# A change to a kernel

A Trainium2 kernel in Tile. Each change is traced through the code before it is run; then its result is given, and at the end why.

## The inputs

From the reference program:

~~~python
D_MODEL = 2048
BATCH = 1
SEQ = 256
DEPTH = 1
DEC_BATCH = 8
DEC_SEQ = 8
PAST_LEN = 2048
PAGE_SIZE = 128
D_SSM = D_MODEL // 2
SSM_GROUP = 16
N_SSM_GROUPS = D_SSM // SSM_GROUP
SSM_STATE = 64
D_CONV = D_MODEL // 2
CONV_WIDTH = 31
D_IN_PROJ = D_SSM + 2 * D_CONV + 2 * D_MODEL
N_EXPERT_GROUPS = 4
EXPERTS_PER_GROUP = 8
N_EXPERTS = N_EXPERT_GROUPS * EXPERTS_PER_GROUP
TOP_K_IN_GROUP = 2
D_EXPERT = D_MODEL // 8
ALPHA = (2 * DEPTH) ** 0.25
BETA = (8 * DEPTH) ** -0.25
LN_EPS = 1e-5
ADA_CHUNKS = 6
kernel_name = "gated_s5_conformer_hmoe_decoder_step"
_first_inputs = setup_inputs
_narrow_inputs = setup_inputs
~~~

The reference program's inputs, by name, type and shape:

~~~text
x_prompt: float32 [1, 256, 2048]
x_sample: float32 [8, 8, 2048]
c_prompt: float32 [1, 2048]
c_sample: float32 [8, 2048]
state_ssm_re: float32 [1, 8, 64, 64]
state_ssm_im: float32 [1, 8, 64, 64]
state_conv: float32 [1, 8, 30, 1024]
w_ada: float32 [1, 2048, 12288]
b_ada: float32 [1, 12288]
w_in: float32 [1, 2048, 7168]
ssm_a_re: float32 [1, 64, 64]
ssm_a_im: float32 [1, 64, 64]
ssm_log_dt: float32 [1, 64]
ssm_b_re: float32 [1, 64, 64, 16]
ssm_b_im: float32 [1, 64, 64, 16]
ssm_c_re: float32 [1, 64, 16, 64]
ssm_c_im: float32 [1, 64, 16, 64]
ssm_d: float32 [1, 1024]
w_s5_val: float32 [1, 1024, 2048]
w_s5_gate: float32 [1, 1024, 2048]
conv_w: float32 [1, 31, 1024]
conv_b: float32 [1, 1024]
conv_ln_g: float32 [1, 1024]
conv_ln_b: float32 [1, 1024]
w_conv_pw: float32 [1, 1024, 2048]
w_out: float32 [1, 2048, 2048]
ln1_g: float32 [1, 2048]
ln1_b: float32 [1, 2048]
moe_w_group: float32 [1, 2048, 4]
moe_b_group: float32 [1, 4]
moe_w_router: float32 [1, 2048, 32]
moe_b_router: float32 [1, 32]
moe_w_up: float32 [1, 32, 2048, 256]
moe_w_gate: float32 [1, 32, 2048, 256]
moe_w_down: float32 [1, 32, 256, 2048]
ln2_g: float32 [1, 2048]
ln2_b: float32 [1, 2048]
~~~

## The kernel

This version passes the check below. Parts that the changes do not touch are left out, as marked.

~~~python
import contextlib
import itertools
import math
import numpy as np
import concourse.bass as bass
import concourse.tile as tile
from concourse import mybir
F32 = mybir.dt.float32
F32R = mybir.dt.float32r
BF = mybir.dt.bfloat16
I32 = mybir.dt.int32
AF = mybir.ActivationFunctionType
OP = mybir.AluOpType
AX = mybir.AxisListType.X
PSUM = bass.MemoryType.PSUM
DRAM = bass.MemoryType.DRAM
D = 2048
KT = D // 128
SEQ = 256
NB = 8
TS = 8
T = SEQ + NB * TS
NS = 1 + NB
# ... lines 24 to 36 left out
TOK = ((0, 128), (128, 128), (256, 64))
# ... lines 38 to 60 left out
GROUPS, TILES, RARE = [], [], []
GBASE = [0] * NE
for _r in ORDER:
    GBASE[_r] = len(GROUPS)
    for _i, _k in enumerate(TILES_OF[_r]):
        if _i >= len(ALWAYS[_r]):
            RARE.append(len(TILES))
        TILES.append((_r, _k, len(GROUPS), 32 * (len(GROUPS) - GBASE[_r])))
# ... lines 69 to 72 left out
for _i, (_r, _k, _, _) in enumerate(TILES):
    if _i in RARE or _k == 4 or _r in FINS:
        continue
    if not PACKS or PACKS[-1][1] + 32 * _k > 128:
        PACKS.append([[], 0])
    assert PACKS[-1][1] % (32 * _k) == 0
    PACKS[-1][0].append((_i, PACKS[-1][1]))
    PACKS[-1][1] += 32 * _k
for _i, (_p, _) in enumerate(PACKS):
    for _t, _s in _p:
        PACK[_t] = _i, _s, _t == _p[-1][0]
C_ID, C_TAU, C_N = 0, 128, 192
R_TRI, R_IO, R_EI, R_31E, R_RG, R_G32, R_SEL = 0, 128, 256, 257, 289, 389, 489
R_SEQ = R_SEL + 8
R_CAP = R_SEQ + 3 * NS
R_N = R_CAP + NE
E_S1, E_S2, E_SEL, E_EI, E_GB, E_TK, E_RW, E_COL = 0, 32, 96, 160, 161, 162, 166, 168
E_N = E_COL + 4 * NT
def constants():
# ... lines 92 to 100 left out
    r[:, R_RG:R_RG + NG] = [k for k, _ in GROUPS]
    r[:, R_G32:R_G32 + NG] = [32 * g for _, g in GROUPS]
# ... lines 103 to 105 left out
    for i in range(2):
        r[:, R_SEQ + NS * i] = 1
    r[p[:64], R_SEQ + 2 * NS + 1 + p[:64] // TS] = 1
# ... lines 109 to 119 left out
    for t, (_, ng, g0, _) in enumerate(TILES):
        e[:, E_COL + t:E_N:NT] = g0 + np.arange(4) % ng
    return c, r, e
def bc(ap, shape):
    return ap.to_broadcast(shape)
def build(tc, A, O):
    nc = tc.nc
    V, S, GP, PE, SY = nc.vector, nc.scalar, nc.gpsimd, nc.tensor, nc.sync
    opened = []
    def pool(**k):
        cm = tc.tile_pool(**k)
        p = cm.__enter__()
        opened.append(cm)
# ... lines 133 to 136 left out
    _, dr = pool(name="dr", bufs=1, space=DRAM)
    _, pp = pool(name="pp", bufs=1, space=PSUM)
    _, p0 = pool(name="p0", bufs=1)
    cmr1, pr1 = pool(name="pr1", bufs=1, side="right")
    cmr2, pr2 = pool(name="pr2", bufs=1, side="right")
    cma, pa = pool(name="pa", bufs=1)
    def acc():
        return pp.tile([128, 512], F32, name="acc", tag="acc", bufs=4)
    def s5p(name="s5p"):
        return pp.tile([128, 512], F32, name=name, tag="s5p", bufs=2)
    def tpp(name="tpp"):
        return pp.tile([128, 512], F32, name=name, tag="tpp", bufs=1)
    def stg(name="stg", shape=(128, T), dt=F32):
        return pa.tile(list(shape), dt, name=name, tag="stg", bufs=7)
    def mm(out, l, r, a, b, skip=True):
        return PE.matmul(out, lhsT=l, rhs=r, start=a, stop=b, skip_group_check=skip)
    tt, ts, stt = V.tensor_tensor, V.tensor_scalar, V.scalar_tensor_tensor
    gt = GP.tensor_tensor
    kc = p0.tile([128, C_N], F32, name="kc")
    S.dma_start(out=kc, in_=A["kc"])
    ident = kc[:, C_ID:C_ID + 128]
    tau = kc[:, C_TAU:C_TAU + 64]
    ones = p0.tile([128, 128], F32, name="ones")
    GP.memset(ones, 1.0)
    ada = p0.tile([128, 96, NS], F32, name="ada", tag="ada")
# ... lines 162 to 167 stand in the diff
    xT_d = dr.tile([KT, 128, T], F32, name="xT_d")
    up_d = dr.tile([8, 128, PW], F32, name="up_d")
    gt_d = dr.tile([32, 128, T], F32, name="gt_d")
    B_d = dr.tile([2, 8, 128, 256], F32R, name="B_d")
    u_d = dr.tile([2, 8, 128, T], F32R, name="u_d")
    us_d = dr.tile([8, 128, T], F32, name="us_d")
    e_d = dr.tile([94, DS], F32, name="e_d")
    w_ada = A["w_ada"][0].rearrange("(k p) m -> p k m", p=128)
    w_in = A["w_in"][0].rearrange("(k p) m -> p k m", p=128)
    w_val = A["w_s5_val"][0].rearrange("(k p) m -> p k m", p=128)
    w_gat = A["w_s5_gate"][0].rearrange("(k p) m -> p k m", p=128)
    w_pw = A["w_conv_pw"][0].rearrange("(k p) m -> p k m", p=128)
# ... lines 180 to 197 stand in the diff
    PE.transpose(ps[:, 0:128], cN[:, 0:128], ident)
    PE.transpose(ps[:, 128:144], cN[:KT, 128:256], ident[:KT, :KT])
    V.tensor_copy(scT[:, :, 1:NS].rearrange("p k b -> p b k"), ps[:, 0:128].rearrange("p (b k) -> p b k", b=NB))
    V.tensor_copy(scT[:, :, 0], ps[:, 128:144])
    def bias_rows():
        bn = stg("bn")
        S.dma_start(out=bn[:96, :128], in_=A["b_ada"][0].rearrange("(k p) -> k p", p=128))
        ps = tpp()
        PE.transpose(ps[:, :96], bn[:96, :128], ident[:96, :96])
# ... lines 207 to 248 stand in the diff
        root = S.activation(tmp, v, AF.Sqrt)
        V.reciprocal(y, tmp)
        tt(tmp, y, y, op=OP.mult)
        tt(tmp, tmp, v, op=OP.mult)
        ts(tmp, tmp, -0.5, 1.5, op0=OP.mult, op1=OP.add)
        tt(y, y, tmp, op=OP.mult)
        return root
    xnT = [pr2.tile([128, 8, T], F32, name=f"xnT{h}", tag=("Y0", "Y1")[h]) for h in range(2)]
    sdb = p0.tile([128, T], F32, name="sdb", tag="sdb")
    def ln0():
        st = stg("st")
        mv = stg("mv")
        for i, (t0, n) in enumerate(TOK):
            for c in range(4):
                V.bn_stats(st[:n, 24 * i + 6 * c:24 * i + 6 * c + 6], xt[i][:n, 512 * c:512 * c + 512])
            V.bn_aggr(mv[:n, 2 * i:2 * i + 2], st[:n, 24 * i:24 * i + 24].rearrange("p (c s) -> p c s", s=6))
            rstd_(mv[:n, 2 * i + 1:2 * i + 2], mv[:n, 16 + i:17 + i], mv[:n, 8 + i:9 + i])
            ts(xt[i][:n], xt[i][:n], mv[:n, 2 * i:2 * i + 1], mv[:n, 8 + i:9 + i], op0=OP.subtract, op1=OP.mult)
# ... lines 267 to 269 left out
        for k in range(KT):
            ps = s5p()
            for i, (t0, n) in enumerate(TOK):
                PE.transpose(ps[:, t0:t0 + n], xt[i][:n, 128 * k:128 * k + 128], ident[:n, :n])
            S.copy(xnT[k // 8][:, k % 8, :], ps[:, :T])
            yield
        ps = tpp()
        for i, (t0, n) in enumerate(TOK):
            mm(ps[:, t0:t0 + n], bc(mv[:n, 24 + i:25 + i], [n, 128]), ident[:n, :n], True, True)
        V.tensor_copy(sdb, ps[:, :T])
        yield
    h_hi = pa.tile([128, KT, T], F32R, name="h_hi", tag="H0")
    h_lo = pa.tile([128, KT, T], F32R, name="h_lo", tag="H1")
    def modulate(out, src, gain, shift):
        ts(out[:, :SEQ], src[:, :SEQ], gain[:, 0:1], shift[:, 0:1], op0=OP.mult, op1=OP.add)
        o, s = (a[:, SEQ:T].rearrange("p (b t) -> p b t", b=NB) for a in (out, src))
        tt(o, s, bc(gain[:, 1:NS, None], [128, NB, TS]), op=OP.mult)
        tt(o, o, bc(shift[:, 1:NS, None], [128, NB, TS]), op=OP.add)
    def make_h(k):
        h = stg("h")[:, :T]
        modulate(h, xnT[k // 8][:, k % 8, :], ada[:, 16 + k, :], ada[:, k, :])
        S.copy(h_hi[:, k, :], h)
# ... lines 292 to 305 left out
        tt(out, out, c.bitcast(F32), op=OP.mult)
    def s5_setup():
        misc = pa.tile([128, 1280], F32, name="misc", tag="us")
        pr, vn, h0s = misc[:, 0:130], misc[:, 256:384], misc[:, 512:1024]
        GP.dma_start(out=pr[0:32, :128], in_=A["ssm_a_re"][0].rearrange("(q h) p -> q (h p)", h=2))
        GP.dma_start(out=pr[32:64, :128], in_=A["ssm_a_im"][0].rearrange("(q h) p -> q (h p)", h=2))
        GP.dma_start(out=pr[64:96, 128:130], in_=A["ssm_log_dt"][0].rearrange("(q h) -> q h", h=2))
        V.tensor_copy(pr[64:96, :128].rearrange("q (h p) -> q h p", h=2), bc(pr[64:96, 128:130, None], [32, 2, 64]))
        ps = tpp()
        PE.transpose(ps[:, :96], pr[:96, :128], ident[:96, :96])
        are, aim, ldt = sp[:, 0, :], sp[:, 1, :], sp[:, 2, :]
        V.tensor_copy(sp[:, 0:3, :], ps[:, :96].rearrange("p (a q) -> p a q", a=3))
        w = pa.tile([128, 16, 32], F32, name="w5", tag="mk")
# ... lines 319 to 322 left out
        tt(w[4], dt_, are, op=OP.mult)
        exp_(mag, w[4], w[2], w[3], wi)
        tt(phi, dt_, aim, op=OP.mult)
# ... lines 326 to 328 left out
        tt(w[5], phi, ph.bitcast(F32), op=OP.subtract)
        cos = pr1.tile([128, NQ, 64], F32, name="cos", tag="ta")
        sin = pr1.tile([128, NQ, 64], F32, name="sin", tag="tb")
        a = pr2.tile([128, NQ, 64], F32, name="ta_", tag="Wa")
        b = pr2.tile([128, NQ, 64], F32, name="tb_", tag="Wb")
        n = pr2.tile([128, NQ, 64], F32, name="tn_", tag="S")
        tb = bc(tau[:, None, :], [128, NQ, 64])
        tt(a, bc(ph.bitcast(F32)[:, :, None], [128, NQ, 64]), tb, op=OP.mult)
        yield 2400
        tt(b, bc(w[5][:, :, None], [128, NQ, 64]), tb, op=OP.mult)
        yield 2200
        tt(n, a, b, op=OP.add)
# ... lines 341 to 350 left out
        tt(a, a, b, op=OP.add)
# ... lines 352 to 366 left out
        tt(den, are, are, op=OP.mult)
        tt(t1, aim, aim, op=OP.mult)
        tt(den, den, t1, op=OP.add)
        V.reciprocal(den, den)
        tt(kre, abr, are, op=OP.mult)
        tt(t1, abi, aim, op=OP.mult)
        tt(kre, kre, t1, op=OP.add)
        tt(kre, kre, den, op=OP.mult)
        tt(kim, abi, are, op=OP.mult)
        tt(t1, abr, aim, op=OP.mult)
        tt(kim, kim, t1, op=OP.subtract)
        tt(kim, kim, den, op=OP.mult)
# ... lines 379 to 385 left out
        tt(bb, bN, kr, op=OP.mult)
        tt(t2, bN, ki, op=OP.mult)
# ... lines 388 to 410 left out
        cN = pr2.tile([128, 2, 8, 2, 64], F32, name="cN", tag="Wa")
        for r, nm in enumerate(("ssm_c_re", "ssm_c_im")):
            GP.dma_start(out=cN[:, r, :, 0, :], in_=A[nm][0].rearrange("(f g) k p -> (g k) f p", f=8))
        yield 0
        V.tensor_copy(cN[:, :, :, 1, :], cN[:, :, :, 0, :])
# ... lines 416 to 418 left out
        for r in range(2):
            for f4 in range(2):
                ps = tpp()
                for i in range(4):
                    PE.transpose(ps[:, 128 * i:128 * i + 128], cN[:, r, 4 * f4 + i].rearrange("p d k -> p (d k)"), ident)
                pv = ps.rearrange("p (j h k) -> p j h k", j=16, h=2)
                for h in range(2):
                    hs = slice(64 * h, 64 * h + 64)
# ... lines 427 to 429 left out
        for i, nm in enumerate(("ssm_d", "conv_b", "conv_ln_g", "conv_ln_b")):
            GP.dma_start(out=vn[8 * i:8 * i + 8, :128], in_=A[nm][0].rearrange("(k p) -> k p", p=128))
        for i, nm in enumerate(("ln1_g", "ln1_b")):
            GP.dma_start(out=vn[32 + 16 * i:48 + 16 * i, :128], in_=A[nm][0].rearrange("(k p) -> k p", p=128))
        ps = tpp()
        PE.transpose(ps[:, :64], vn[:64, :128], ident[:64, :64])
        V.tensor_copy(vT, ps[:, :64])
        cwn = pr2.tile([32, DS], F32, name="cwn", tag="Wb")
        GP.dma_start(out=cwn[:CW], in_=A["conv_w"][0])
        ps = tpp()
        pick = ident[:CW, 0:32].rearrange("p (r s) -> p s r", s=4)
# ... lines 441 to 448 left out
        V.tensor_reduce(oneh, ident.rearrange("p (a c) -> p c a", a=4), axis=AX, op=OP.add)
        yield 700
        h0 = p0.tile([128, 2, NB, NQ], F32, name="h0", tag="h0")
        cst["h0"] = h0
        for r, nm in enumerate(("state_ssm_re", "state_ssm_im")):
            v = A[nm][0].rearrange("b (q h) p -> (b q) (h p)", h=2)
# ... lines 455 to 457 left out
        ps = tpp()
        for i in range(4):
            PE.transpose(ps[:, 128 * i:128 * i + 128], h0s[:, 128 * i:128 * i + 128], ident)
        V.tensor_copy(h0.rearrange("p r b q -> p (r b q)"), ps)
        yield 500
    def split(raw_ap, n):
        hi = pa.tile([128, 1024], F32R, name="whi", tag="whi", bufs=2)
        lo = pa.tile([128, 1024], F32R, name="wlo", tag="wlo", bufs=2)
        with tc.high_priority(offset=100):
            S.copy(hi[:, :n], raw_ap)
# ... lines 468 to 473 left out
    def gemm(wv, c0, nk, xh, xl, evac):
        pss = []
        def load(k0):
            raw = raw_tile()
            SY.dma_start(out=raw.rearrange("p (k m) -> p k m", k=4), in_=wv[:, k0:k0 + 4, c0:c0 + 256])
            return split(raw, 1024)
        def prod(k0, hi, lo):
            if not pss:
                pss.extend(acc() for _ in range(2))
            for k4 in range(4):
                k = k0 + k4
# ... lines 485 to 490 left out
        for k0 in range(0, nk, 4):
            yield load, prod, k0
    class Side:
        def __init__(self, *g):
            self.g, self.debt = list(g), 0.0
        def give(self, ns):
            self.debt += ns
            while self.g and self.debt > 0:
                c = next(self.g[0], None)
                if c is None:
                    self.g.pop(0)
                else:
                    self.debt -= c
            if not self.g:
                self.debt = 0.0
        def flush(self):
            self.give(1e12)
    hh = (lambda k: h_hi[:, k, :]), (lambda k: h_lo[:, k, :])
    first = [acc() for _ in range(4)] + [s5p() for _ in range(2)]
    def k_outer(k):
        make_h(k)
        raw = raw_tile()
        SY.dma_start(out=raw[:, :768], in_=w_in[:, k, 0:768])
        hi, lo = split(raw[:, :768], 768)
        for m in range(6):
# ... lines 516 to 527 stand in the diff
                setup.give(800)
            else:
# ... lines 530 to 535 stand in the diff
    def ev_us(j, ps):
        uf = stg("uf")[:, :T]
        uh, ul = stg("uh", (128, T), F32R), stg("ul", (128, T), F32R)
        S.copy(uf, ps)
        S.dma_start(out=us_d[j], in_=uf)
        S.copy(uh, ps)
        tt(ul, ps, uh.bitcast(F32), op=OP.subtract)
        for x, part in enumerate((uh, ul)):
            sp_ = GP.dma_start(out=u_d[x, j], in_=part)
        if j == 7:
            with tc.issue_after(sp_.ins):
                for h in range(2):
                    GP.dma_start(out=xT_d[8 * h:8 * h + 8].rearrange("k p t -> p k t"), in_=xnT[h])
                GP.dma_start(out=O["conv_s"][0, :, 0:CW - 1 - TS], in_=A["state_conv"][0, :, TS:CW - 1])
    for m in range(6):
        ev_us(m, first[m][:, :T])
    uca, pds, later = {}, {}, []
    sc = A["state_conv"][0].rearrange("(i b) t c -> (b t) i c", i=2)
    def ev_ua(j, ps):
        c = j - 8
        uca[c] = stg("uca")
        S.copy(uca[c][:, :T], ps)
        pd = pds[c] = pr2.tile([128, PW], F32, name="pd", tag="pd", bufs=2)
        GP.dma_start(out=pd[:4 * (CW - 1), 32:288].rearrange("p (i c) -> p i c", i=2), in_=sc[:, :, 128 * c:128 * c + 128])
    def ev_ub(j, ps):
        c = j - 16
        s = stg("ucb")
# ... lines 563 to 565 left out
        def tail():
            ps_ = pd[:, PS:PS + NB * PB].rearrange("p (b t) -> p b t", b=NB)
            tp = tpp()
            for i in range(2):
                PE.transpose(tp[:, 120 * i:120 * i + 120], pd[:120, 32 + 128 * i:160 + 128 * i], ident[:120, :120])
            S.copy(ps_[:, :, 0:CW - 1], tp[:, :240].rearrange("p (b t) -> p b t", b=NB))
            S.copy(ps_[:, :, CW - 1:], a[:, SEQ:T].rearrange("p (b t) -> p b t", b=NB))
            S.copy(pd[:, CW - 1:PS], a[:, :SEQ])
# ... lines 574 to 576 left out
            tp = tpp()
            PE.transpose(tp[:94, :128], a[:, 226:320], ident)
            e = stg("uce")
            V.tensor_copy(e[:94, :128], tp[:94, :128])
            GP.dma_start(out=e_d[:, 128 * c:128 * c + 128], in_=e[:94, :128])
        later.append(tail)
    def ev_g(j, ps):
        s = stg("gt")
        S.activation(s[:, :T], ps, AF.Sigmoid)
        S.dma_start(out=gt_d[j - 24], in_=s[:, :T])
    y_hl = {}
    spare = {}
    def s5():
        cos, sin, Cl, h0 = (cst[k] for k in ("cos", "sin", "Cl", "h0"))
        mag, cm, sm = sp[:, 3, :], sp[:, 4, :], sp[:, 5, :]
        fp = p0.tile([128, 2, NQ], F32, name="fp")
        def load(ft):
            Bs = pr2.tile([128, 4, 2, 128], F32R, name="Bs", tag="Bq", bufs=1)
            us = pa.tile([128, 4, T], F32R, name="us", tag="us")
            for q in range(4):
                rows = slice(32 * q, 32 * q + 32)
# ... lines 598 to 603 left out
        spare["T"] = pr2.tile([128, 1920], F32, name="s5T", tag="T")
        spare["S"] = pr2.tile([128, 2048], F32, name="s5S", tag="S")
        tA, tB = (spare[k][:, :1280].rearrange("p (s q t) -> p s q t", s=5, q=4) for k in "TS")
        y_hl["hi"] = pr2.tile([128, 8, T], F32R, name="y_hi", tag="Y0")
        y_hl["lo"] = pr2.tile([128, 8, T], F32R, name="y_lo", tag="Y1")
        for b in range(4):
            q0 = 8 * b
            W = (pr2.tile([128, 5, 8, 64], F32, name="Wre", tag="Wa"),
                 pr2.tile([128, 5, 8, 64], F32, name="Wim", tag="Wb"))
            mk = pa.tile([128, 8, 64], F32, name="mk", tag="mk")
            V.tensor_copy(mk, bc(mag[:, q0:q0 + 8, None], [128, 8, 64]))
            V.memset(mk[:, :, 0:1], 0.0)
            yield 1600
            def tab(x, w, qs):
                if w == 0:
                    return bc(x[:, None, qs, :], [128, 4, 4, 64])
                return bc(x[:, qs, None, 0:TS], [128, 4, NB, TS])
# ... lines 621 to 624 left out
            for f in range(2):
                ft = 2 * b + f
                Bs, us = stack
                for j in range(4):
                    for r in range(2):
                        ps = s5p()
                        mm(ps[:, :T], Bs[:, j, r, :], us[:, j, :], True, True)
                        S.copy(W[r][:, :, 4 * f + j, :], ps[:, :T].rearrange("p (s t) -> p s t", s=5))
                if ft < 7:
                    stack = load(ft + 1)
                qs = slice(q0 + 4 * f, q0 + 4 * f + 4)
# ... lines 636 to 668 left out
            for r in range(2):
                ws = W[r][:, 4].rearrange("p q (s t) -> p q s t", s=NB)
                tv = t3[:, r, :64].rearrange("p (q s) -> p q s", q=8)
# ... lines 672 to 677 left out
            for f in range(2):
# ... lines 679 to 704 left out
                S.copy(y_hl["hi"][:, ft, :], yg[:, :T])
                tt(y_hl["lo"][:, ft, :], yg[:, :T], y_hl["hi"][:, ft, :].bitcast(F32), op=OP.subtract)
                yield 900
        for r, (np_, ns_) in enumerate((("re_p", "re_s"), ("im_p", "im_s"))):
            tp = tpp()
            e = stg("fe")
            PE.transpose(tp[:32, :128], fp[:, r, :], ident)
            V.tensor_copy(e[:32, :128], tp[:32, :128])
            GP.dma_start(out=O[np_][0, 0].rearrange("(q h) p -> q (h p)", h=2), in_=e[:32, :128])
            for i in range(2):
                tp = tpp()
                PE.transpose(tp[:, :128], h0[:, r, 4 * i:4 * i + 4, :].rearrange("p b q -> p (b q)"), ident)
                e = stg("fe")
                V.tensor_copy(e[:, :128], tp[:, :128])
# ... lines 719 to 722 left out
    wide = pa.tile([128, 4, 8, 32], F32, name="wide", tag="ct")
    vf = pa.tile([128, 8, T], F32, name="vf", tag="U")
    def conv():
        for c in range(8):
            gt(wide, bc(cwS[:, c, :, :, None], [128, 4, 8, 32]), bc(oneh[:, None, None, :], [128, 4, 8, 32]), op=OP.mult)
            for t0, n, o0, m in ((0, CW - 3 + SEQ, 0, SEQ), (PS, NB * PB - 2, SEQ, NB * TS)):
                xs = [spare[k][:, 1280 + 304 * i:1584 + 304 * i] for k in "TS" for i in range(2)]
                for j, x in enumerate(xs):
                    v = up_d[c, 32 * j:32 * j + 32, t0:t0 + n]
                    GP.dma_start(out=x[:, :n], in_=bass.AP(v.tensor, v.offset, [[1, 4]] + list(v.ap)))
                yield 3500
                ps, lead = s5p("cv"), None
                for r in range(8):
                    rows = slice(0, 128 if r < 7 else 96)
                    for j in (3, 0, 1, 2):
# ... lines 738 to 742 left out
                        with tc.issue_after(lead.ins) if lead else contextlib.nullcontext():
                            lead = mm(ps[32 * j:32 * j + 32, :m], wide[rows, j, r, :], x, r == 0, r == 7)
                S.activation(vf[:, c, o0:o0 + m], ps[:, :m], AF.Identity, bias=vT[:, 8 + c:9 + c])
                yield 2000
    def conv_norm():
# ... lines 748 to 750 left out
        ps = s5p()
        for c in range(8):
            mm(ps[:, :T], ones, vf[:, c, :], c == 0, c == 7)
        yield 4000
        mu = stg("cmu")[:, :T]
        ts(mu, ps[:, :T], 1.0 / DS, None, op0=OP.mult)
        ps = s5p()
        for c in range(8):
            tt(vf[:, c, :], vf[:, c, :], mu, op=OP.subtract)
            sq = stg("csq")[:, :T]
            S.activation(sq, vf[:, c, :], AF.Square)
            yield 450
            mm(ps[:, :T], ones, sq, c == 0, c == 7)
        yield 1500
        va, tm = stg("cva")[:, :T], stg("ctm")[:, :T]
# ... lines 766 to 770 left out
    def conv_out():
        rs = vv["rs"]
        v_ = pa.tile([128, 2, 8, T], F32R, name="vhl", tag="H1")
        vv["hi"], vv["lo"] = v_[:, 0], v_[:, 1]
        for c in range(8):
# ... lines 776 to 780 left out
            S.copy(hi, v)
# ... lines 782 to 784 left out
    def run_main(gens, sides=(), extra=None, before=None):
        def last():
            if ahead:
                prod, k0, hl, fn, sd, ev = ahead.pop()
# ... lines 789 to 791 left out
                later.clear()
                prod(k0, *hl)
                while due:
                    due.pop(0)()
                for x, ns in sd:
                    x.give(ns)
                if ev:
                    ev.give(1.0)
        for g in gens:
            for load, prod, k0 in g:
                hl = load(k0)
                last()
                ahead.append((prod, k0, hl, before, sides, extra))
                before = None
        if not gens:
            last()
# ... lines 808 to 828 stand in the diff
    def g2_step(n):
        for _ in range(n):
            next(g2s, None)
    side, cside = Side(), Side()
    SD = [(side, PACE["s5"]), (cside, PACE["conv"])]
    run_main([gemm(w_in, 768, KT, *hh, ev_us)])
    for i in range(4):
        run_main([gemm(w_in, 1024 + 256 * i, KT, *hh, ev_ua), gemm(w_in, 2048 + 256 * i, KT, *hh, ev_ub)], SD, ada_rest,
                 (lambda: side.g.append(s5())) if i == 0 else None)
    run_main([gemm(w_in, 3072 + 256 * i, KT, *hh, ev_g) for i in range(16)], SD, ada_rest,
             lambda: cside.g.extend((conv(), conv_norm())))
    m = pa.tile([128, KT, T], F32, name="m", tag="H0")
    m_hi, m_lo = [], []
    vh = (lambda k: vv["hi"][:, k, :]), (lambda k: vv["lo"][:, k, :])
    def ev_pw(j, ps):
        gc = stg("gc")[:, :T]
        GP.dma_start(out=gc, in_=gt_d[16 + j])
        tt(m[:, j, :], gc, ps, op=OP.mult)
    def flush_conv():
        cside.flush()
        cside.g.append(conv_out())
        cside.flush()
    run_main([gemm(w_pw, 256 * i, 8, *vh, ev_pw) for i in range(8)], SD, ada_rest, flush_conv)
    yy = (lambda k: y_hl["hi"][:, k, :]), (lambda k: y_hl["lo"][:, k, :])
    val = {}
    def ev_val(j, ps):
        val[j] = stg("val")
        S.copy(val[j][:, :T], ps)
    def ev_gate(j, ps):
        if not m_lo:
            m_hi.append(pa.tile([128, KT, T], F32R, name="m_hi", tag="H1"))
            m_lo.extend(pr.tile([128, 4, T], F32R, name=f"m_lo{i}", tag=t)
                        for i, (pr, t) in enumerate(((pr1, "ta"), (pr1, "tb"), (pr1, "tc"), (pr2, "Bq"))))
        s, gs = stg("sg"), stg("gs")
# ... lines 863 to 868 left out
        S.copy(m_hi[0][:, j, :], m[:, j, :])
        tt(m_lo[j // 4][:, j % 4, :], m[:, j, :], m_hi[0][:, j, :].bitcast(F32), op=OP.subtract)
    run_main([gemm(w, 256 * i, 8, *yy, ev) for i in range(8) for w, ev in ((w_val, ev_val), (w_gat, ev_gate))],
             SD, ada_rest, side.flush)
    r = pa.tile([128, KT, T], F32, name="r", tag="H0")
    xw = [pr2.tile([128, 512 * n], F32R, name=f"t_{t}", tag=t)
          for t, n in (("Wa", 5), ("Wb", 5), ("S", 4), ("Y0", 5), ("Y1", 5))]
    parts_of = [x[:, 512 * i:512 * i + 512] for x in xw for i in range(x.shape[1] // 512)]
    parts_of = [parts_of[6 * c:6 * c + 6] for c in range(4)]
    gTv = [x[5][:108].rearrange("p (kk f) -> p kk f", kk=4) for x in parts_of]
    kr = pa.tile([128, R_N], F32, name="kr", tag="us")
    w36 = pr2.tile([128, KT, 36], F32, name="w36", tag="pd", bufs=2)
    wg = pr2.tile([128, 1780], F32, name="wg", tag="T")
    wst = wg[:, 0:1024].rearrange("p (k c) -> p k c", k=KT)
    gp = wg[:, 1024:1600].rearrange("p (k a s) -> p k a s", k=KT, a=4)
    br, GWs = wg[0:1, 1600:1744], wg[:108, 1744:1780]
    gpx = xw[0][:, :KT * 108].rearrange("p (k c) -> p k c", k=KT)
    sums = p0.tile([128, 8], F32, name="sums")
    lg, lb = vT[:, 32:48], vT[:, 48:64]
    bal = p0.tile([128, KT], F32, name="bal")
    def prep():
        GP.dma_start(out=kr, in_=A["kr"])
        GP.dma_start(out=w36[:, :, 0:32], in_=A["moe_w_router"][0].rearrange("(k p) e -> p k e", p=128))
        GP.dma_start(out=w36[:, :, 32:36], in_=A["moe_w_group"][0].rearrange("(k p) e -> p k e", p=128))
        GP.dma_start(out=br[:, 108:140], in_=A["moe_b_router"])
        GP.dma_start(out=br[:, 140:144], in_=A["moe_b_group"])
# ... lines 895 to 898 left out
        sc = stg("sc")
# ... lines 900 to 902 left out
        ps = tpp()
        mm(ps[:, 0:1], ones, q[:, 0:1], True, True)
        ts(q[:, 1:2], ps[:, 0:1], 1.0 / D, None, op0=OP.mult)
        ts(bt, lb, q[:, 1:2], None, op0=OP.subtract)
        tt(gb, lg, bt, op=OP.mult)
        tt(b2, bt, bt, op=OP.mult)
# ... lines 909 to 916 left out
        mm(ps[:, 8:12], ones, q[:, 4:8], True, True)
        V.tensor_copy(sums[:, 0:4], ps[:, 8:12])
        s1, sh = ada[:, 64:80, :], ada[:, 48:64, :]
        tt(gp[:, :, 0, :], s1, bc(lg[:, :, None], [128, KT, NS]), op=OP.mult)
        tt(gp[:, :, 1, :], s1, bc(bt[:, :, None], [128, KT, NS]), op=OP.mult)
        V.tensor_copy(gp[:, :, 2, :], s1)
        V.tensor_copy(gp[:, :, 3, :], sh)
        gv = gp.rearrange("p k a s -> p k (a s)")
        S.copy(gpx[:, :, 0:36], gv)
        S.copy(gpx[:, :, 36:72], gv)
        tt(gpx[:, :, 72:108], gv, gpx[:, :, 0:36].bitcast(F32), op=OP.subtract)
        gx = gpx.bitcast(F32)
        for k4 in range(4):
            ps = tpp()
            for k in range(4):
                PE.transpose(ps[:108, 128 * k:128 * k + 128], gx[:, 4 * k4 + k, :], ident)
            S.copy(gTv[k4], ps[:108].rearrange("p (f kk) -> p kk f", kk=4))
        ps = tpp()
# ... lines 935 to 1013 left out
    rbp.append(pr2.tile([128, 4 * T], F32, name="rb", tag="Bq"))
# ... lines 1015 to 1028 left out
    def x1(i):
        t0, n = TOK[i]
# ... lines 1031 to 1048 left out
    SY.dma_start(out=ke[:, :E_N], in_=A["ke"])
# ... lines 1050 to 1059 left out
    for i, (t0, n) in enumerate(TOK):
# ... lines 1061 to 1070 left out
    tt(t1, mu, mu, op=OP.mult)
# ... lines 1072 to 1076 left out
    tt(i1, va, a1, op=OP.mult)
    stt(ez, mu, c_g, s_g, op0=OP.mult, op1=OP.subtract)
    tt(ez, ez, a1, op=OP.mult)
# ... lines 1080 to 1082 left out
    tt(t1, t1, mu, op=OP.mult)
    tt(t1, t1, s_ggr2, op=OP.add)
    tt(t1, t1, a1, op=OP.mult)
    stt(t2, mu, c_gb, s_gb, op0=OP.mult, op1=OP.subtract)
    stt(t1, t2, -2.0, t1, op0=OP.mult, op1=OP.add)
    tt(t1, t1, a1, op=OP.mult)
    ts(t1, t1, c_b2, 1.0 / D, op0=OP.add, op1=OP.mult)
    tt(t2, ez, ez, op=OP.mult)
    tt(va, t1, t2, op=OP.subtract)
# ... lines 1092 to 1095 left out
    tt(pcol, a1, a2, op=OP.mult)
# ... lines 1097 to 1110 left out
    for i, (t0, n) in enumerate(TOK):
# ... lines 1112 to 1115 left out
    for i, (t0, n) in enumerate(TOK):
# ... lines 1117 to 1130 left out
        tt(oh, x, bc(mx, [128, 3, n]), op=OP.is_lt)
        stt(oh, oh, 1000.0, pl, op0=OP.mult, op1=OP.add)
        V.tensor_reduce(ix, oh, axis=AX, op=OP.min)
        tt(oh, pl, bc(ix, [128, 3, n]), op=OP.is_equal)
# ... lines 1135 to 1138 left out
    tt(ge, gl, bc(gm, [128, 3, 4]), op=OP.subtract)
    S.activation(ge, ge, AF.Exp)
    el, es = cut(3, 4, 8), cut(3, 8)
# ... lines 1142 to 1147 left out
    tt(e2, m2, m1, op=OP.subtract)
# ... lines 1149 to 1209 left out
        tt(tm2, tmp, oh[c], op=OP.mult)
# ... lines 1211 to 1221 left out
        ps = acc()
        for i, (t0, n) in enumerate(TOK):
# ... lines 1224 to 1241 left out
    cmm, pm = pool(name="pm", bufs=1, reuse_waits="tile")
# ... lines 1243 to 1278 left out
    slot, lane, grp = cut(2, 3), cut(2, 3), cut(2, 3)
# ... lines 1280 to 1283 left out
    ol, rv = ov[:, 0:33], ov[:, 33:].rearrange("p (j a t) -> p a j t", j=4, a=3)
# ... lines 1285 to 1293 left out
        tt(grp, slot, lane, op=OP.subtract)
# ... lines 1295 to 1309 left out
    for c in range(4):
        tv = [x.rearrange("p (f kk) -> p kk f", kk=4) for x in parts_of[c][:5]]
        for h in range(2):
            for kk in range(4):
                ps = acc()
                for n, t in enumerate(tv):
                    mm(ps[:, :T], t[:, kk, :], oht[:, n // 2, T * h:T * h + T], n == 0, False)
                mm(ps[:, :T], gTv[c][:, kk, :], rso[h], False, True)
                (S.copy if (kk + h) % 2 else V.tensor_copy)(XS[:, 4 * c + kk, T * h:T * h + T], ps[:, :T])
# ... lines 1319 to 1330 left out
    cm2, pm2 = pool(name="pm2", bufs=1, side="right", reuse_waits="tile")
# ... lines 1332 to 1336 left out
    iota1 = p0.tile([128, T], F32, name="iota1", tag="sdb")
# ... lines 1338 to 1342 left out
    cla, clb = (p0.tile([128, n], F32, name=nm, tag=nm[2:]) for n, nm in ((256, "clsp"), (161, "clcwT")))
    hots = [(hots[0], cla[:, 128:]), (hots[1], clb[:, 33:])]
    oc, u = cla[:, :128].rearrange("p (j c) -> p j c", j=4), clb[:, :33]
    th = p0.tile([128, 33], F32, name="th", tag="bT")
    GP.iota(th, pattern=[[TS, 33]], base=SEQ + 1 - TS, channel_multiplier=0, allow_small_or_imprecise_dtypes=True)
    GP.memset(th[:, 0:1], 0.0)
    plo = p0.tile([128, 2, 256], F32R, name="plo", tag="h0")
    tidg = p0.tile([128, len(PACKS)], F32, name="tidg")
    wu = p0.tile([128, NT], F32, name="wu")
    tt(wu, wl[:, :NT], wl[:, NT:], op=OP.mult)
    todo = []
    def tick(n=1):
        for _ in range(min(n, len(todo))):
            todo.pop(0)[1]()
    def drain(kind):
        while any(k == kind for k, _ in todo):
            tick()
    def operands(t, xg):
        _, ng, g0, _ = TILES[t]
        for g in range(ng):
# ... lines 1363 to 1365 left out
            state[g % 2] = (V.tensor_copy if g % 2 == 0 else S.copy)(xg[:, :, 32 * g:32 * g + 32],
# ... lines 1367 to 1370 left out
    def up(t, ps, xg, k, w):
        ng = TILES[t][1]
        ksn = 4 // ng
        for g in range(ng):
            q = (k % ksn) * ng + g
            mm(ps[32 * q:32 * q + 32, :], xg[:, k, 32 * g:32 * g + 32], w, k < ksn, k >= KT - ksn)
    HS, HB = 20, 300
    def soon(rk):
        return tc.high_priority(offset=HB) if HB and ORDER.index(rk) >= HS else contextlib.nullcontext()
    def stage_a(tl, n):
        x = []
        for t in tl:
            rk, ng, _, _ = TILES[t]
            if rk in LATE:
                xg = late[t]["xg"]
            elif ng == 2:
                xg = operands(t, beside(64 * KT).rearrange("p (k l) -> p k l", k=KT))
            else:
                if ng == 4:
                    drain("b")
                xg = operands(t, pm2.tile([128, KT, 32 * ng], F32, name="xg", tag=f"xg{ng}", bufs=2 if ng == 1 else 1))
            x.append((t, s5p("up") if ng == 2 else tpp("up"), xg))
        if tl and rk == FINS[-3]:
            before_late()
        for k in range(KT):
# ... lines 1396 to 1398 left out
            if rk not in FINS:
                tick((k + 1) * n // KT - k * n // KT)
            elif k % 4 == 3:
                tick(FT if rk not in LATE else FL if rk == LATE[0] else (6, 5, 3, 2)[k // 4])
        return [ps for _, ps, _ in x]
    def masks(tids, n):
        hots.reverse()
        hot, cl = hots[0]
        for c, m, c1 in ((0, SEQ, 0), (SEQ, 64, SEQ + 64)):
            GP.tensor_scalar(hot[:n, c1:c1 + m], iota1[:n, c:c + m], tids[:n], None, op0=OP.is_equal)
        return hot, classes(tids, n, cl)
    def classes(tids, n, cl):
        GP.tensor_scalar(u[:n], th[:n], tids[:n], None, op0=OP.is_le)
        gt(oc[:n], u[:n, None, :32].to_broadcast([n, 4, 32]), u[:n, None, 1:].to_broadcast([n, 4, 32]), op=OP.subtract)
        ps = acc()
        mm(ps[:, :n], oc[:n].rearrange("p j c -> p (j c)"), ident[:n, :n], True, True)
        S.copy(cl[:, :n], ps[:, :n])
        return cl
# ... lines 1417 to 1430 stand in the diff
        S.copy(hi, v)
        tt(lo, v, hi, op=OP.subtract)
    def parts(o, p, zs, rows, start=True, stop=True):
        r = zs[p // 2][1]
        mm(o, rows[r], phi[r, p // 4, :], start, False)
        mm(o, rows[r], plo[r, p // 4, :], False, stop)
    def prompt(p, zs, hot, i):
        o = acc()
        parts(o[:, :256], p, zs, hot[:, 128 * i:128 * i + 128])
        x = x1tok[i][:, 256 * p:256 * p + 256]
        tt(x, x, o[:, :256], op=OP.add)
    def sample(p, zs, hot, so):
        h = p // 4
        one = zs[p // 2][1] != zs[(p // 2 + 2) % 4][1]
        if one or not h:
            so[0] = acc()
# ... lines 1447 to 1450 left out
    def spread(zs, hot, cl):
        so, ps = [None], [0, 4, 1, 5, 2, 6, 3, 7]
# ... lines 1453 to 1456 left out
        f = [lambda: gate(0, zs, cl)]
        for p, p1 in zip(ps, ps[1:] + [None]):
            if p1:
                f += [lambda p1=p1: gate(p1, zs, cl)]
# ... lines 1461 to 1469 left out
    def before_fin(t):
        hot, cl = masks(tid[:, t:t + 1], 128)
        gz = beside(1024)[:, 512:]
        gates(cl, gz)
        if not fx:
            fx.append(pm2.tile([128, D], F32, name="fx", tag="xg4", bufs=1))
            fx.append(pm2.tile([128, 2, 128], F32R, name="hx", tag="a4", bufs=1))
        hx = fx[1]
        GP.tensor_scalar(hx.rearrange("p a s -> p (a s)"), iota1[:, :256], 0.0, None, op0=OP.mult)
        for c in range(4):
            r, h = slice(32 * c, 32 * c + 32), c // 2
# ... lines 1481 to 1483 left out
    def put(o, lhs, r=slice(0, 128), start=True):
# ... lines 1485 to 1489 left out
    def adds(t, i, c):
        hot, hx, _ = fins[t]
        r = slice(32 * c, 32 * c + 32)
        lhs, r = (hot[r, 128 * i:128 * i + 128], r) if i < 2 else (hx[:, c, :], slice(0, 128))
        o = put(acc(), lhs, r)
# ... lines 1495 to 1498 left out
    def scale(t, pd):
        tt(z5, pd, fins[t][2], op=OP.mult)
        S.copy(hi5, z5)
        tt(lo5, z5, hi5, op=OP.subtract)
    def tile_of(rk):
        return next(t for t, x in enumerate(TILES) if x[0] == rk)
# ... lines 1505 to 1509 left out
        add = [lambda i=i, c=c: adds(t, i, c) for i in (2, 0, 1) for c in range(2 if i == 2 else 4)]
        return [lambda: scale(t, pd), *add[:2], lambda: before_fin(nxt), *add[2:]]
    def stage_b(t, ps, rare=None):
        rk, ng, g0, _ = TILES[t]
        sg = pm2.tile([128, FE], F32, name="sg", tag="sg", bufs=1)
        aT = pm2.tile([128, 2, 32 * ng], F32, name="aT", tag="aT", bufs=2)
# ... lines 1516 to 1520 left out
        elif rare:
            hot, cl = masks(tid[:, t:t + 1], 128)
            zs = [(beside(1024)[:, 512 * (c % ng):512 * (c % ng) + 512], slice(m_ * (c // ng), m_ * (c // ng) + m_))
                  for c in range(4)]
        elif ng == 4:
            hot, cl = masks(tid[:, t:t + 1], 128)
            z = pm2.tile([128, D], F32, name="zb", tag="xg4", bufs=1)
            zs = [(z[:, 512 * c:512 * c + 512], slice(0, 128)) for c in range(4)]
        else:
# ... lines 1530 to 1532 left out
            if last:
                hot, cl = masks(tidg[:, pi:pi + 1], s0 + m_)
# ... lines 1535 to 1636 left out
    def before_late():
# ... lines 1638 to 1672 left out
        steps = [lambda f=f, t=t: f(t) for t in (b, a) for f in (row, late_gates, places_)]
# ... lines 1674 to 1686 left out
    cols = ke[:, E_N:E_N + 32]
# ... lines 1688 to 1706 left out
        ps = acc()
# ... lines 1708 to 1728 left out
    def root(st):
        _, va, tmp, _, _ = small(st)
# ... lines 1731 to 1736 left out
        tt(tmp, rs, rs, op=OP.mult)
        tt(tmp, tmp, va, op=OP.mult)
        ts(tmp, tmp, -0.5, 1.5, op0=OP.mult, op1=OP.add)
        tt(rs, rs, tmp, op=OP.mult)
# ... lines 1741 to 1779 left out
        tt(z, pd, z, op=OP.mult)
# ... lines 1781 to 1789 left out
        L, same = late[t], fx[0][:, 768:896]
# ... lines 1791 to 1793 left out
        ps = acc()
# ... lines 1795 to 1807 left out
    def late_out(t):
        for o, i in ((O["y_s"].rearrange("b t (c n) -> (b t c) n", c=4), 1),
                     (O["y_p"].rearrange("o t (c n) -> (o t c) n", c=4), 0)):
            ins = GP.indirect_dma_start(
# ... lines 1812 to 1830 left out
        free.extend(w for w, _ in wts[rk][lo:hi])
        prefetch()
    held = []
    DF = 4
    prefetch()
    def when(i, thr, engines):
        _, cnt = nc.values_load_multi_w_load_instructions(
# ... lines 1838 to 1873 left out
        for t, ps in zip(tl, stage_a(tl, 16 if rk == FINS[0] else 0 if rk in FINS else SA if len(tl) == 1 else 0)):
# ... lines 1875 to 1905 left out
def kernel(**inputs):
# ... lines 1907 to 1911 left out
    A = {n[3:]: nc.dram_tensor(n, a.shape, mybir.dt.from_np(a.dtype), kind="ExternalInput").ap()
# ... lines 1913 to 1918 left out
~~~

## The check

Each version is built for the chip and then run in the instruction-level simulator with its race detector on. The run must end, and the outputs must be finite and agree with the reference within bounds. A version can fail by a data race, a semaphore race, a deadlock, NaN or inf, wrong values, a read of memory that it has not written, or a refusal by the build. The simulator fills memory that was never written with NaN and refuses most reads of bytes that still belong to an earlier tile. Tile gives a tile its slot at its first write; tiles of one tag take their slots in the order in which the code first writes them, while other ready work may be reordered; a deadlock over slots is found when the kernel is built.

## Change 1, to the kernel above

~~~diff
--- before.py
+++ after.py
@@ -162,6 +162,10 @@
     scT = p0.tile([128, KT, 32], F32, name="scT", tag="scT")
     bT = p0.tile([128, 96], F32, name="bT", tag="bT")
     vT = p0.tile([128, 64], F32, name="vT")
+    g2row = p0.tile([128, 2, 256], F32, name="g2row")
+    pair = g2row[:, 0, 0:64]
+    pv_ = ident.rearrange("p (a h s) -> p a h s", a=2, h=2)
+    tt(pair.rearrange("p (a s) -> p a s", a=2), pv_[:, :, 0], pv_[:, :, 1], op=OP.add)
     cwS = p0.tile([128, 8, 4, 8], F32, name="cwS", tag="cwT")
     oneh = p0.tile([128, 32], F32, name="oneh")
     sp = p0.tile([128, 8, 32], F32, name="sp", tag="sp")
@@ -180,18 +184,17 @@
     w_out = A["w_out"][0].rearrange("(k p) m -> p k m", p=128)
     def raw_tile():
         return pa.tile([128, 1024], F32, name="raw", tag="raw", bufs=4)
-    xt = []
-    for i, (t0, n) in enumerate(TOK):
-        x = pr2.tile([128, D], F32, name=f"xt{i}", tag=("Wa", "Wb", "S")[i])
-        if i < 2:
-            SY.dma_start(out=x, in_=A["x_prompt"][0, t0:t0 + n])
-        else:
-            SY.dma_start(out=x[:n], in_=A["x_sample"].rearrange("b s d -> (b s) d"))
-        xt.append(x)
+    cN = pa.tile([128, 256], F32, name="cN", tag="stg", bufs=7)
+    SY.dma_start(out=cN[:, 0:128], in_=A["c_sample"].rearrange("b (k p) -> (b k) p", p=128))
+    SY.dma_start(out=cN[:KT, 128:256], in_=A["c_prompt"].rearrange("b (k p) -> (b k) p", p=128))
+    xt = [pr2.tile([128, D], F32, name=f"xt{i}", tag=("Wa", "Wb", "S")[i]) for i in range(3)]
+    def x_load():
+        for i, (t0, n) in enumerate(TOK):
+            if i < 2:
+                SY.dma_start(out=xt[i], in_=A["x_prompt"][0, t0:t0 + n])
+            else:
+                SY.dma_start(out=xt[i][:n], in_=A["x_sample"].rearrange("b s d -> (b s) d"))
     GP.memset(scT, 0.0)
-    cN = stg("cN")
-    S.dma_start(out=cN[:, 0:128], in_=A["c_sample"].rearrange("b (k p) -> (b k) p", p=128))
-    S.dma_start(out=cN[:KT, 128:256], in_=A["c_prompt"].rearrange("b (k p) -> (b k) p", p=128))
     S.activation(cN[:, 0:128], cN[:, 0:128], AF.Silu)
     S.activation(cN[:KT, 128:256], cN[:KT, 128:256], AF.Silu)
     ps = tpp()
@@ -207,42 +210,43 @@
         V.tensor_copy(bT, ps[:, :96])
         for part in (1, 4):
             V.tensor_scalar(bT[:, 16 * part:16 * part + 16], bT[:, 16 * part:16 * part + 16], 1.0, None, op0=OP.add)
-    def ada_set(cols, n, tok_major=None):
-        ps = tok_major[0] if tok_major else pp.tile([128, 512], F32, name="adp", tag="adp", bufs=1)[:, :n]
-        kk = 256 // n
-        runs = []
-        for j, c in enumerate(cols):
-            if runs and runs[-1][0] + n * runs[-1][2] == c:
-                runs[-1][2] += 1
-            else:
-                runs.append([c, j, 1])
-        for k0 in range(0, KT, kk):
-            raw = raw_tile()
-            rv = raw.rearrange("p (k g n) -> p k g n", k=kk, g=4)
-            for c, j, m in runs:
-                SY.dma_start(out=rv[:, :, j:j + m, :].rearrange("p k g n -> p k (g n)"),
-                             in_=w_ada[:, k0:k0 + kk, c:c + m * n])
-            for k in range(kk):
-                for j in range(4):
-                    mm(ps[32 * j:32 * j + 32, :n], scT[:, k0 + k, :], rv[:, k, j, :],
-                       k0 + k == 0, k0 + k == KT - 1 and not tok_major)
+    def four(ops):
+        lead = mm(*ops[0])
+        with tc.issue_after(lead.ins):
+            for x in ops[1:]:
+                mm(*x)
+    rawu = pa.tile([128, 2560], F32, name="rawu", tag="U")
+    more = [rawu[:, 1024 * i:1024 * i + 1024] for i in range(2)]
+    more.append(pa.tile([128, 1024], F32, name="rawc", tag="ct"))
+    begun = itertools.count()
+    def ada_load(cols, k):
+        i = next(begun) % 8
+        raw = more[i // 2] if i % 2 and i < 7 and len(more) else raw_tile()
+        if cols[1] == cols[0] + 512:
+            SY.dma_start(out=raw, in_=w_ada[:, k, cols[0]:cols[0] + 1024])
+        else:
+            for a, c in enumerate(cols):
+                SY.dma_start(out=raw[:, 512 * a:512 * a + 512], in_=w_ada[:, k, c:c + 512])
+        return raw
+    def ada_set(cols):
+        ps = pp.tile([128, 512], F32, name="adp", tag="adp", bufs=1)
+        for k in range(0, KT, 2):
+            raws = [ada_load(cols, k + h) for h in range(2)]
+            four([(ps[64 * a + 32 * h:64 * a + 32 * h + 32, :], scT[:, k + h, :], raws[h][:, 512 * a:512 * a + 512],
+                   k == 0, k == KT - 2) for h, a in ((1, 1), (0, 0), (0, 1), (1, 0))])
             yield
-        if tok_major:
-            for j, c in enumerate(cols):
-                mm(ps[32 * j:32 * j + 32, :n], ones[0:1, 0:32], tok_major[1][0:1, c - 5 * D - tok_major[2]:c - 5 * D - tok_major[2] + n], False, True)
             yield
-            return
-        es = [stg("ae")[:, :128] for i in range(n // 128)]
+        es = [stg("ae")[:, :256] for i in range(2)]
         for i, e in enumerate(es):
-            S.copy(e, ps[:, 128 * i:128 * i + 128])
+            S.copy(e, ps[:, 256 * i:256 * i + 256])
         yield
-        for i, e in enumerate(es):
-            tp = tpp()
-            PE.transpose(tp[:, :128], e, ident)
-            tv = tp[:, :128].rearrange("p (g s) -> p g s", g=4)
-            for j, c in enumerate(cols):
-                f = c // 128 + i
-                tt(ada[:, f, :], tv[:, j, :NS], bc(bT[:, f:f + 1], [128, NS]), op=OP.add)
+        tp = tpp()
+        for i in range(4):
+            mm(tp[:, 64 * i:64 * i + 64], es[i // 2][:, 128 * (i % 2):128 * (i % 2) + 128], pair, True, True)
+        tv = tp[:, :256].rearrange("p (i a s) -> p a i s", i=4, a=2)
+        for a, c in enumerate(cols):
+            f = c // 128
+            tt(ada[:, f:f + 4, :], tv[:, a, :, :NS], bc(bT[:, f:f + 4, None], [128, 4, NS]), op=OP.add)
         yield
     def rstd_(v, tmp, y):
         ts(v, v, EPS, None, op0=OP.add)
@@ -516,12 +520,14 @@
             mm3(first[m][:, :T], hi[:, 128 * m:128 * m + 128], lo[:, 128 * m:128 * m + 128],
                 hh[0](k), hh[1](k), k == 0, k == KT - 1)
     setup, norm = Side(s5_setup()), ln0()
-    next(norm)
     for q in range(4):
-        for i, _ in enumerate(ada_set([D + 512 * q, D + 512 * q + 256, 512 * q, 512 * q + 256], 256)):
+        for i, _ in enumerate(ada_set([D + 512 * q, 512 * q])):
             if q == 0:
                 if i == 2:
+                    x_load()
+                if i == 3:
                     bias_rows()
+                    next(norm)
                 if 6 <= i < 15:
                     next(norm, None)
                     next(norm, None)
@@ -530,6 +536,7 @@
                 if i % 4 == 3 and i < 16:
                     k_outer(4 * q - 4 + i // 4)
                 setup.give(1100)
+    more.clear()
     for k in range(12, 16):
         k_outer(k)
     setup.flush()
@@ -808,21 +815,30 @@
     def chain(*gs):
         for g in gs:
             yield from g
-    g2row = p0.tile([128, 2, 256], F32, name="g2row")
     def ada_g2():
         psg = pp.tile([128, 512], F32, name="adp", tag="adp", bufs=1)
-        for i in range(2):
-            brow = raw_tile()
-            SY.dma_start(out=brow[0:1], in_=A["b_ada"][0:1, 5 * D + 1024 * i:5 * D + 1024 * i + 1024])
-            yield from ada_set([5 * D + 1024 * i + 256 * j for j in range(4)], 256,
-                               (psg[:, 256 * i:256 * i + 256], brow, 1024 * i))
+        for k in range(KT + 1):
+            raws = []
+            for i in range(2):
+                raw, c = raw_tile(), 5 * D + 1024 * i
+                if k < KT:
+                    SY.dma_start(out=raw, in_=w_ada[:, k, c:c + 1024])
+                else:
+                    SY.dma_start(out=raw[0:1], in_=A["b_ada"][0:1, c:c + 1024])
+                raws.append(raw)
+            r = slice(0, 128 if k < KT else 1)
+            four([(psg[32 * j:32 * j + 32, :], scT[:, k, :] if k < KT else ones[0:1, 0:32],
+                   raws[j // 2][r, 512 * (j % 2):512 * (j % 2) + 512], k == 0, k == KT) for j in (3, 0, 1, 2)])
+            if k < KT:
+                yield
+                yield
         S.copy(g2row.rearrange("p i n -> p (i n)"), psg)
         yield
     PACE = dict(s5=2100, conv=1700)
     def steps(g, cost):
         for _ in g:
             yield cost
-    ada_rest = Side(steps(chain(*[ada_set([p * D + 1024 * i + 256 * j for j in range(4)], 256)
+    ada_rest = Side(steps(chain(*[ada_set([p * D + 1024 * i, p * D + 1024 * i + 512])
                                   for p in (2, 4, 3) for i in range(2)]), 1.3))
     g2s = ada_g2()
     ada_last = Side(steps(g2s, 2.4))
@@ -1417,14 +1433,14 @@
     def gates(cl, gz):
         gp = [acc() for h in range(2)]
         for p in range(8):
-            j = slice(32 * (p % 4), 32 * (p % 4) + 32)
-            mm(gp[p % 2][32 * (p // 2):32 * (p // 2) + 32, :256], cl[j, :32], g2row[j, p // 4, :], True, True)
+            j = slice(32 * (p // 2), 32 * (p // 2) + 32)
+            mm(gp[p % 2][j, :256], cl[j, :32], g2row[j, p % 2, :], True, True)
         for h in range(2):
             S.copy(gz[:, 256 * h:256 * h + 256], gp[h][:, :256])
     def gate(p, zs, cl):
         z, r = zs[p // 2]
-        j, ps = slice(32 * (p % 4), 32 * (p % 4) + 32), acc()
-        mm(ps[r, :256], cl[j, :r.stop - r.start], g2row[j, p // 4, :], True, True)
+        j, ps = slice(32 * (p // 2), 32 * (p // 2) + 32), acc()
+        mm(ps[r, :256], cl[j, :r.stop - r.start], g2row[j, p % 2, :], True, True)
         v = z[r, 256 * (p % 2):256 * (p % 2) + 256]
         hi, lo = phi[r, p // 4, :], plo[r, p // 4, :]
         tt(v, v, ps[r, :256], op=OP.mult)
~~~

### Trace

1. The hunks, in order.
 - Hunk 1: `g2row` (p0, 2 KiB per partition) moves up. Its first 64 columns become `pair`, written by one VectorE add over `ident`.
 - Hunk 2: `cN` (tag stg) loads on SY. The `xt0..2` writes (pr2 tags Wa, Wb, S) move into `x_load()`.
 - Hunk 3: `ada_set` becomes two 512-wide columns with two k per bank `adp`, gains raw buffers on tags U and ct, and sums through `pair`.
 - Hunk 4: `x_load()` runs at q=0, i=2. `bias_rows()` and the first `next(norm)` run at i=3.
 - Hunk 5: `more.clear()`.
 - Hunk 6: `ada_g2` uses one bank, and `ada_rest` uses new column lists.
 - Hunk 7: `gates` and `gate` index `g2row` by `p // 2`, `p % 2`.

2. `pair`. The view `(a h s)` has a=2, h=2, s=32, so `pair[p, 32a+s] = ident[p, 64a+s] + ident[p, 64a+32+s]`. `ident` is loaded by `S.dma_start(out=kc...)` earlier. The add has two SBUF inputs at partition 0 and writes [128,2,32]. It is legal and written before use.

3. `ada_set`, k=0. Odd k (h=1) writes partitions 32–63 and 96–127, and even k writes 0–31 and 64–95. With a=0 and a=1 that makes four separate quadrants of one bank. All four start at k=0 and stop at k=14. The Trainium skill's PSUM page clears `has_written` per bank and quadrant, so the four groups do not clear each other. Every operand uses all 128 rows, so there is one row tile. At k=14, h=1 covers k=15.

4. The sum. `es[i//2][:, 128*(i%2)...]` as lhsT against `pair` gives `tp[f, 64i+32a+s]`, the odd and even halves added. `tv` is `p a i s`, so `tv[:, a, :, :NS]` is [128,4,9], matching `ada[:, f:f+4, :]` and the bias. For q=3, f is 28 and 12, ending at 31 and 15. Each `tp` matmul is a complete group, so a later start loses no sum.

5. Trip counts. The old set had 16+2 yields and the new one has 8·2+2 = 18, so i still runs 0..17. `k_outer(4q-4+i//4)` still reads `ada` columns finished in the previous q. The six sets at 1.3 cost 140.4. The printed mains with `ada_rest` give 32+64+16+32 = 144 units, as before.

6. Raw buffers. `i % 8` of 1, 3, 5 uses `more[0..2]`. `rawu` is 2560 columns, the size of `vf`, and `rawc` is 1024, the size of `wide`. Both views end at 2048 or less. Both names stop being used at `more.clear()`, before `wide` and `vf` are first written. Whether another U or ct tile exists inside the omitted setup lines is not printed.

7. `g2row` layout. `psg` quadrant j takes `raws[j//2][.., 512*(j%2)..]`, which is offset 512j. Block p of 256 columns is therefore at quadrant p//2, half p%2. For p=5 the offset is 1280 = 512·2+256, giving quadrant 2, half 1. `gates` and `gate` index the same way. The bias row enters at k=16 with `ones[0:1]` as a one-row contraction. `g2s` has 33 yields instead of 35, and `next(g2s, None)` tolerates that.
   Could the copy into `g2row` destroy `pair` before `ada_rest` finishes? Both use g2row bytes under tracked dependencies, and 144 units exceed 140.4. The driver of `ada_last` is omitted, so this closes only as far as printed.

8. `gates` now has row tile and column tile both equal to p//2. In `gp[0]`, p=0,2,4,6 writes quadrants 0..3, each once. No quadrant is shared by two row tiles. The skill's measured error is for one bank × quadrant, so that case is absent.

9. First-write order on Wa, Wb and S. Before, all three `xt` tiles were first written ahead of every setup tile. Now `x_load` is at i=2, while `setup.give(800)` in the q==0 arm runs at every i, after the i tests. Which setup tiles get written at i=0 and i=1?
   - `give` resumes the generator while debt > 0. At i=0 debt is 800, so the first segment of `s5_setup` runs.
   - The first printed yield is `yield 2400`, directly after `tt(a, ...)`, where `a` is pr2 tag Wa. On the printed lines `a` is written at i=0 and debt becomes -1600.
   - At i=1 debt is -800, so nothing runs. At i=2 `x_load()` writes xt0 (Wa), xt1 (Wb), xt2 (S). Debt then reaches 0, and `> 0` fails.
   - `b` (Wb) and `n` (S) are first written at i=3 or later.
   The order is Wa: a, xt0; Wb: xt1, b; S: xt2, n.

10. Does that inversion stall, or can reordering clear it?
   - xt0's DMA needs `a` released. `a` is still read by `tt(n, a, b, op=OP.add)`.
   - That add needs `b`, whose slot needs xt1 released.
   - xt1 is last read by ln0's transposes for k=0..15. Each k opens an `s5p` tile (bufs=2) whose first write is the transpose of xt[0], and `S.copy(xnT...)` frees it only after all three. So k=2 onward cannot proceed without xt0.
   The cycle is xt0 → a → b → xt1 → transposes → xt0. Reordering other ready work cannot break it, since the order within each tag is fixed.

11. How far does it rest on unseen lines? The omitted pieces 319–322 and 326–328 could hold a yield. Costs summing to 1600 or more before `tt(a...)` would keep `a` behind `x_load`. A yield below that sum, or `yield 0`, changes nothing, because the 1600 given by i=1 still reaches `tt(a...)`. `b` cannot come before i=2 in any case, because of the 2400. In the old order all three `xt` tiles preceded a, b and n, so no crossing existed.

12. Weighing. Arithmetic, layout, quadrants and trip counts close. The crossed slot order of step 10 stands on the printed lines and would be met when the kernel is built, ahead of any value. The doubt is a large omitted yield. The forecast is a slot deadlock.

Verdict before the run: it deadlocks (chance of passing: 42 in 100).

### Result

The version passed the check.

## Why change 1 passed

A near version deadlocked:

~~~text
DeadlockException: Deadlock detected!
Tile rawu_107 (needed by I-176, InstDMACopy from kernel.py::228) is waiting for a slot of tag 'U' of pool 'pa' (bufs=1); all of that tag's slots are held by rawu_106.
Tile raw_283 (needed by I-284, InstDMACopy from kernel.py::228) is waiting for a slot of tag 'raw' (without tag= or offset=, a tile's tag is its name) of pool 'pa' (bufs=4); all of that tag's slots are held by raw_173, raw_236, raw_245, raw_248.
Tile th_10782 (needed by I-10783, InstIota from kernel.py::1362) is waiting for a slot of tag 'bT' of pool 'p0' (bufs=1); all of that tag's slots are held by bT_78.
[cut]
~~~

From that version to this one:

~~~diff
--- before.py
+++ after.py
@@ -216,5 +216,6 @@
             for x in ops[1:]:
                 mm(*x)
-    more = [pa.tile([128, 2560], F32, name="rawu", tag="U")[:, 1024 * i:1024 * i + 1024] for i in range(2)]
+    rawu = pa.tile([128, 2560], F32, name="rawu", tag="U")
+    more = [rawu[:, 1024 * i:1024 * i + 1024] for i in range(2)]
     more.append(pa.tile([128, 1024], F32, name="rawc", tag="ct"))
     begun = itertools.count()
~~~

The easiest place to break is the extra raw buffers. `rawu = pa.tile([128, 2560], F32, name="rawu", tag="U")` is called once, and `more` holds two slices of it, so both views share one slot. `ada_load` writes them at counter values 1 and 3, and again at 9 and 11. `rawc` has tag ct, taken at 5. `more.clear()` ends their use before `vf` and `wide` take those tags.

The near version called `pa.tile` inside the comprehension, giving two tiles on a one-slot tag. `rawu_106` takes U at load 1 and is used again at load 9, while `rawu_107` is first written at load 3. The first cannot be released until load 9 and its matmul. Those follow load 3 in the same accumulation into `adp`. The message names exactly this: `rawu_107`, needed by I-176, waits for U held by `rawu_106`. The waits of `raw_283` and of `th_10782` on `bT_78` are likely consequences, since stalled sets free neither the raw buffers nor the bias.

The deciding rule comes from the build message and Tile's slot rule: a tile holds its tag's only slot until its last access, even between uses. Slices of one tile need no second slot.

On a chip. No chip run of this version is shown, and a pass in the simulator leaves that open.

The trace in hindsight. Step 9 went wrong, and step 10 built on it. It took "The first printed yield is `yield 2400`" as the generator's first yield and placed `tt(a, ...)` at i=0. Only 1600 is given before `x_load()` at i=2, and the printed body is broken twice before that multiply, so the order a, xt0 was never established. Step 11 named this condition, yet step 12 still called the cycle standing on the printed lines. The cycle of step 10 would be real if `a` were written first; the build's success indicates that it was not, and the passing version therefore lacks that fault. Which yield keeps the order is not shown.

Step 6 followed the views' sizes and `more.clear()` but never asked how many tiles stand behind two views that are reused every eight loads. The single `rawu = pa.tile(...)` answers that from the printed code. The recounts of 18 yields per set, 140.4 against 144 units, and 33 against 35 yields hold.

To carry over. When a change adds hand-rotated buffers on a tag with one slot, count the `tile()` calls behind the views and check that no tile is reused after a later tile of that tag is first written. A crossed slot order also needs the first-write order proved, not inferred from the first visible yield.
